# A change to a kernel

A Trainium2 kernel in Tile. Each change is traced through the code before it is run; then its result is given, and at the end why.

## The inputs

From the reference program:

~~~python
D_MODEL = 1024
BATCH = 1
SEQ = 256
DEPTH = 1
CHUNK = 64
CONV_DIM = D_MODEL
CONV_WIDTH = 31
GLA_HEADS = 4
GLA_DK = D_MODEL // 2
GLA_DV = D_MODEL
GLA_HK = GLA_DK // GLA_HEADS
GLA_HV = GLA_DV // GLA_HEADS
GATE_RANK = 16
GATE_TAU = 16.0
N_GROUPS = 8
EXPERTS_PER_GROUP = 8
N_EXPERTS = N_GROUPS * EXPERTS_PER_GROUP
TOP_K = 2
D_EXPERT = D_MODEL // 2
MOE_BLOCK = 128
LN_EPS = 1e-5
RMS_EPS = 1e-6
DEEPNORM_ALPHA = (2.0 * DEPTH) ** 0.25
DEEPNORM_BETA = (8.0 * DEPTH) ** -0.25
IN_SPLITS = (CONV_DIM, CONV_DIM, GLA_DK, GLA_DK, GLA_DV, GLA_DV, GATE_RANK, D_MODEL, D_MODEL)
D_IN_PROJ = sum(IN_SPLITS)
PLE_DIM = 256
EPS = 1e-6
LRU_WIDTH = 1024
LRU_BLOCKS = 8
LRU_BLOCK = LRU_WIDTH // LRU_BLOCKS
LRU_CONV = 4
LRU_C = 8.0
N_HEADS = 8
HEAD_DIM = 128
N_KV_HEADS = 2
GROUP = N_HEADS // N_KV_HEADS
ATTN_WIDTH = N_HEADS * HEAD_DIM
KV_WIDTH = N_KV_HEADS * HEAD_DIM
IDX_HEADS = 8
IDX_DIM = 64
TOPK_MAX = 256
Q_BLOCK = 128
N_BUCKETS = 32
MAX_DISTANCE = 128
D_FF = 3072
def setup_inputs(seed=0):
    out = dict(first_inputs(seed))
    for name, value in second_inputs(seed + 1).items():
        if name != "x":
            out[name + "_2"] = value
    return out
def setup_inputs(seed=0):
    import zlib
    import numpy as np
    out = dict(_drawn_inputs(seed))
    spreads = {}
    factors = {'b_in': 3.885,
     'conv_b': 3.681,
     'conv_ln_g': 2.86,
     'conv_ln_b': 5.34,
     'b_conv_out': 4.132,
     'b_gate_up': 3.554,
     'gla_norm_g': 3.708,
     'b_router_group': 6.873,
     'b_router_expert': 7.423,
     'lru_conv_b_2': 4.165,
     'lru_ba_2': 64.0,
     'lru_bx_2': 43.147,
     'q_norm_2': 8.0,
     'k_norm_2': 8.0,
     'ffn_conv_b_2': 8.0,
     'ple_norm_2': 7.568}
    for name, (base, spread) in spreads.items():
        noise = np.random.default_rng([zlib.crc32(name.encode()), seed]).standard_normal(out[name].shape)
        drawn = base * np.exp(spread * noise) if base else spread * noise
        out[name] = __import__('jax').numpy.asarray(drawn.astype(out[name].dtype))
    for name, factor in factors.items():
        out[name] = (out[name] * factor).astype(out[name].dtype)
    return out
~~~

## The kernel

This version passes the check below. Parts that the changes do not touch are left out, as marked.

~~~python
import math
from contextlib import ExitStack
import numpy as np
import concourse.bass as bass
import concourse.tile as tile
from concourse import mybir
F32 = mybir.dt.float32
F32R = mybir.dt.float32r
I32 = mybir.dt.int32
U32 = mybir.dt.uint32
AF = mybir.ActivationFunctionType
ALU = mybir.AluOpType
AX = mybir.AxisListType
PSUM = bass.MemoryType.PSUM
T = 256
D = 1024
P = 128
KC = D // P
# ... lines 19 to 23 left out
N_EXP = 64
CAP = 32
# ... lines 26 to 84 left out
def layout(inp):
# ... lines 86 to 88 left out
    out["x"] = np.ascontiguousarray(x.reshape(NT, P, D).transpose(1, 0, 2)).reshape(P, NT * D)
    out["xT"] = np.ascontiguousarray(x.T.reshape(KC, P, T).transpose(1, 0, 2)).reshape(P, KC * T)
# ... lines 91 to 103 left out
    out["wsm"] = np.ascontiguousarray(wf.reshape(KC, P, -1).transpose(1, 0, 2)).reshape(P, -1)
# ... lines 105 to 109 left out
    wm = np.empty((N_EXP, 6, P, 2, 1024), np.float32)
    wm[:, 0:4, :, :, 0:512] = g["w1"][0].reshape(N_EXP, 4, 2, P, 512).transpose(0, 1, 3, 2, 4)
    wm[:, 0:4, :, :, 512:1024] = g["w3"][0].reshape(N_EXP, 4, 2, P, 512).transpose(0, 1, 3, 2, 4)
    wm[:, 4:6] = g["w2"][0].reshape(N_EXP, 4, P, 2, 512).transpose(0, 3, 2, 1, 4).reshape(N_EXP, 2, P, 2, 1024)
    out["wm"] = wm.reshape(N_EXP, 6, P, 2048)
# ... lines 115 to 125 left out
    out["wsm2"] = np.ascontiguousarray(w.reshape(KC, P, -1).transpose(1, 0, 2)).reshape(P, -1)
# ... lines 127 to 129 left out
    wp = g["w_ple_proj_2"][0].reshape(2, P, 2, 512).transpose(2, 1, 0, 3).reshape(2, P, D)
# ... lines 131 to 154 left out
class Builder:
    def __init__(self, tc, I, ctx, probe=None):
        self.tc, self.nc, self.I = tc, tc.nc, I
# ... lines 158 to 161 left out
        self.after, self.ready = None, []
        pool = lambda **k: ctx.enter_context(tc.tile_pool(**k))
        self.cpool = pool(name="cpool", bufs=1)
        self.ring = pool(name="ring", bufs=N_RING[0])
# ... lines 166 to 171 left out
        self.x1 = self.cpool.tile([P, NT, D], F32, tag="x1", name="x1")
        self.pa, self.pb = pool(name="pa", bufs=1), pool(name="pb", bufs=1)
        self.gain = self.cpool.tile([P, D], F32, tag="gain", name="gain")
# ... lines 175 to 177 left out
    def t(self, pool, shape, tag, dt=F32, bufs=None):
        kw = {} if bufs is None else {"bufs": bufs}
        return pool.tile(shape, dt, tag=tag, name=self.nm(tag), **kw)
# ... lines 181 to 295 left out
    def setup(self):
        nc, I = self.nc, self.I
# ... lines 298 to 300 left out
        self.xt = self.t(self.ring, [P, KC, T], "w")
        for h in range(2):
            hs = slice(4 * h, 4 * h + 4)
            nc.sync.dma_start(self.xt[:, hs, :], I["xT"].rearrange("p (k t) -> p k t", k=KC)[:, hs, :])
# ... lines 305 to 308 left out
        self.wsm = self.t(cp, [P, KC, 88], "wsm")
        self.rel = self.t(cp, [32, 8], "rel")
        nc.sync.dma_start(self.wsm, I["wsm"].rearrange("p (k c) -> p k c", k=KC))
# ... lines 312 to 317 left out
    def block1(self):
        nc, I, tc = self.nc, self.I, self.tc
        self.W, self.wi = I["w1"], 0
        ident = self.c("ident")
        with ExitStack() as es:
# ... lines 323 to 340 left out
            xh, xl = s8([P, KC, T], F32R), s8([P, KC, T], F32R)
# ... lines 342 to 357 left out
            def dec0():
                ps = self.ps()
                for k in range(KC):
                    nc.tensor.matmul(ps[:16, :T], self.wsm[:, k, 0:16], xtv[:, k, :], start=(k == 0), stop=(k == KC - 1))
# ... lines 362 to 388 left out
            acc = self.t(self.pa, [P, 8, T], "w")
# ... lines 390 to 398 left out
            pa = {}
            def ev_g(j, o):
                sg = e2([P, 2, T])
                for i in range(2):
                    m = 2 * j + i
                    nc.scalar.activation(sg[:, i, :], o[:, i, :], AF.Sigmoid, bias=self.v("b_g", m))
                    nc.vector.scalar_tensor_tensor(u[:, m, :], pa[j][:, i, :], self.v("b_a", m), sg[:, i, :], ALU.add, ALU.mult)
                self.bg += [lambda m=m, k=k: tap(m, k) for k in reversed(range(CW)) for m in (2 * j, 2 * j + 1)]
            for i in range(4):
                self.proj_T(1, xh, xl, pa.__setitem__, i)
# ... lines 409 to 519 left out
            self.early.append(self.load(I["wm"][0, 5], self.pa))
# ... lines 521 to 525 left out
            ln = self.t(s, [P, 2 * D], "w")
            for i, n in enumerate(("ln1_g", "ln1_b")):
                o, w = ROW[n]
                nc.sync.dma_start(ln[:, i * D:(i + 1) * D], I["row"][0:1, o:o + w].to_broadcast([P, w]))
# ... lines 530 to 537 left out
            def rbias0():
                ps = self.ps()
                for k in range(KC):
# ... lines 541 to 551 left out
            self.ln1 = st, ln[:, 0:D], ln[:, D:2 * D]
    def conv_norm(self, acc, s8, q4, g4, zs):
# ... lines 554 to 557 left out
        def n1():
# ... lines 559 to 561 left out
            nc.scalar.mul(mean, ps[:, :T], 1.0 / D)
# ... lines 563 to 572 left out
        def n3():
            for t in range(NT):
                rs = self.t(self.small, [P, 1], "crs")
                self.rpow(rs, pv[t][:, 0:1], 1.0 / D, LN_EPS)
# ... lines 577 to 591 left out
    def route(self, q, al, pool):
# ... lines 593 to 602 left out
        x1T = self.t(pool, [P, KC, T], "w")
# ... lines 604 to 608 left out
        for t in range(NT):
# ... lines 610 to 619 left out
            for k in range(KC):
                nc.tensor.matmul(ps[:, :72], x1T[:, k, ts], self.wsm[:, k, 16:88], start=(k == 0), stop=(k == KC - 1))
# ... lines 622 to 669 left out
        rk = self.rk
# ... lines 671 to 674 left out
        nc.vector.scalar_tensor_tensor(rk, ps[:, 0:128].rearrange("p (t e) -> p t e", t=NT), 1.0, ind, ALU.add, ALU.mult)
        nc.vector.tensor_scalar(rk, rk, -1.0, None, ALU.add)
# ... lines 677 to 688 left out
        for t in range(NT):
            spread(self.wt[:, t, :], e1, t)
# ... lines 691 to 695 left out
        self.probe("rk", rk)
        self.probe("wt", self.wt)
        return cnt
    def gather(self, G, xg, ne):
        nc = self.nc
        n = ne * CAP
        for k in range(KC):
# ... lines 703 to 706 left out
            eng(xg[:, k, :n], ps[:, :n])
    def expert(self, wts, xg, c0, ys, r0, q, last=False):
        nc = self.nc
        pa = self.ps()
        for k in range(KC):
            w = wts[k // 2][:, (k % 2) * 1024:(k % 2 + 1) * 1024]
            for j in range(4):
                nc.tensor.matmul(pa[j * 32:(j + 1) * 32, :256], xg[:, k, c0:c0 + CAP], w[:, j * 256:(j + 1) * 256],
                                 start=(k == 0), stop=(k == KC - 1), tile_position=(0, j * 32), skip_group_check=True)
        h = self.t(q, [64, 256], "h")
        nc.scalar.activation(h, pa[0:64, :256], AF.Silu)
        nc.vector.tensor_tensor(h, h, pa[64:128, :256], ALU.mult)
        pt = self.ps()
        for i in range(2):
            nc.tensor.transpose(pt[:, i * 64:(i + 1) * 64], h[:, i * P:(i + 1) * P], self.c("ident")[0:64, 0:64])
        hT = self.t(q, [P, 2, 2, CAP], "hT")
        nc.vector.tensor_copy(hT, pt[:, 0:128].rearrange("p (i a c) -> p i a c", i=2, a=2))
        for c in range(2):
            py = self.ps()
            for k in range(4):
                w = wts[4 + c][:, k * 512:(k + 1) * 512]
                for j in range(4):
                    nc.tensor.matmul(py[j * 32:(j + 1) * 32, :P], hT[:, k % 2, k // 2, :], w[:, j * P:(j + 1) * P],
                                     start=(k == 0), stop=(k == 3), tile_position=(0, j * 32), skip_group_check=True)
            if last:
                eng = nc.scalar.copy if c else nc.vector.tensor_copy
                eng(ys[:, c * P:(c + 1) * P], py[:, :P])
                continue
            for j in range(4):
                eng = nc.scalar.copy if j % 2 else nc.vector.tensor_copy
                eng(ys[r0:r0 + CAP, c * 512 + j * P:c * 512 + (j + 1) * P], py[j * 32:(j + 1) * 32, :P])
    def combine(self, WT, ys, rows=P):
        for t in range(NT):
            for c in range(2):
                self.nc.tensor.matmul(self.acc[t][c], WT[:rows, t * P:(t + 1) * P], ys[:rows, c * 512:(c + 1) * 512],
                                      start=False, stop=True, skip_group_check=True)
    def moe(self):
        nc, tc = self.nc, self.tc
        wm = self.I["wm"]
        with ExitStack() as es:
            es.enter_context(self.moe_ctx)
            pool = lambda **k: es.enter_context(tc.tile_pool(side="right", **k))
            q = pool(name="mq", bufs=2)
            s = pool(name="ms", bufs=1)
            self.rk = self.t(s, [P, NT, 64], "rk", bufs=1)
            self.wt = self.t(s, [P, NT, 64], "wt", bufs=1)
            r3 = es.enter_context(ExitStack())
            ring3 = r3.enter_context(tc.tile_pool(name="ring3", bufs=N_RING[2], side="right"))
            cnt = self.route(self.t(s, [P, D], "ys"), self.t(s, [P, NT, 4 * CAP], "W"), ring3)
            rk, wt = self.rk, self.wt
            iota = self.c("iota")
            turn = [self.s1, self.pb, self.s1, self.s1, self.g8, self.pa] + [self.ring2] * N_RING[1] + [self.g8] * 3 \
                + [self.s1] * 2 + [self.ring] * N_RING[0] + [ring3] * N_RING[2]
            self.nl = 6
            def load(src):
                if self.early:
                    return self.early.pop(0)
                pool = turn[self.nl % len(turn)]
                self.nl += 1
                return load(src) if pool is self.pb and self.rb is not None else self.load(src, pool)
            self.rb = None
            for g in range(16):
                gs = slice(g * 4, (g + 1) * 4)
                G = self.t(s, [P, NT, 4 * CAP], "G")
                W = self.t(s, [P, NT, 4 * CAP], "W")
                for t in range(NT):
                    Gv = G[:, t].rearrange("p (e c) -> p e c", c=CAP)
                    nc.vector.tensor_tensor(
                        Gv, iota[:, 0:CAP].rearrange("p (o c) -> p o c", o=1).to_broadcast([P, 4, CAP]),
                        rk[:, t, gs].rearrange("p (e o) -> p e o", o=1).to_broadcast([P, 4, CAP]), ALU.is_equal)
                    nc.vector.tensor_tensor(
                        W[:, t].rearrange("p (e c) -> p e c", c=CAP), Gv,
                        wt[:, t, gs].rearrange("p (e o) -> p e o", o=1).to_broadcast([P, 4, CAP]), ALU.mult)
                xg = self.t(s, [P, KC, 4 * CAP], "xg")
                self.gather(G, xg, 4)
                ps = self.ps()
                for t in range(NT):
                    nc.tensor.transpose(ps[:, t * P:(t + 1) * P], W[:, t, :], self.c("ident"))
                WT = self.t(s, [P, T], "WT")
                nc.scalar.copy(WT, ps[:, :T])
# ... lines 787 to 792 stand in the diff
                        lg, lb = lgb[:, 0:D], lgb[:, D:]
                        rows = self.spread_row(lg, "ln2_g") + self.spread_row(lb, "ln2_b")
                    if e == 62:
                        for f in rows:
                            f()
                    self.expert(wts, xg, i * CAP, ys, i * CAP, q)
                    if e == 1:
                        tabs = self.moe_rest_tables(cnt, s)
                    if e == E_BIAS:
                        self.rb = self.t(self.pb, [P, 8, T], "w")
# ... lines 803 to 810 stand in the diff
                for c in range(2):
                    self.ln_stats(st, t, c, self.acc[t][c])
            ss = self.t(self.small, [P, NT, 2], "rss")
            for t in range(NT):
                self.norm_end(self.x1[:, t, :], self.norm_gain(st, t, self.acc[t], self.x1[:, t, :], lg)[0], lb)
                for c in range(2):
                    self.sq_half(ss, t, c)
            self.probe("x2", self.x1)
            r3.close()
            return ss
    def moe_rest_tables(self, cnt, s):
        nc = self.nc
        f = lambda tag: self.t(s, [P, 64], tag, bufs=1)
        st, en = f("nbs"), f("nbe")
        w = self.t(s, [P, NT, 4 * CAP], "W")
        nb, tmp = w[:, 0, 0:64], w[:, 1, 0:64]
        nc.vector.tensor_scalar(nb, cnt, float(CAP), None, ALU.is_gt)
        for m in range(2, T // CAP):
            nc.vector.tensor_scalar(tmp, cnt, float(CAP * m), None, ALU.is_gt)
            nc.vector.tensor_tensor(nb, nb, tmp, ALU.add)
        nc.vector.tensor_tensor_scan(en, self.ones[:, 0:64], nb, 0.0, ALU.mult, ALU.add)
        nc.vector.tensor_tensor(st, en, nb, ALU.subtract)
        tot = self.t(s, [P, 1], "ntot", I32, bufs=1)
        nc.vector.tensor_copy(tot, en[:, 63:64])
        jc = self.t(s, [P, 1], "jc", bufs=1)
        nc.vector.memset(jc, 0.0)
        return st, en, tot, jc
    def moe_rest(self, tabs, rk, wt, s, q):
        nc, tc = self.nc, self.tc
        st, en, tot, jc = tabs
        iota = self.c("iota")
        total = nc.values_load(tot[0:1, 0:1], min_val=0, max_val=N_BLK)
        with tc.If(total > 0):
            with tc.For_i(0, total, 1):
                S = self.t(s, [P, 64], "rS", bufs=1)
                a = self.t(s, [P, 64], "ra", bufs=1)
                nc.vector.tensor_scalar(S, st, jc, None, ALU.is_le)
                nc.vector.tensor_scalar(a, en, jc, None, ALU.is_gt)
                nc.vector.tensor_tensor(S, S, a, ALU.mult)
                ef = self.t(s, [P, 2], "ref", bufs=1)
                ei = self.t(s, [P, 1], "rei", I32, bufs=1)
                nc.vector.tensor_tensor(a, S, iota, ALU.mult)
                nc.vector.tensor_reduce(ef[:, 0:1], a, AX.X, ALU.add)
                nc.vector.tensor_copy(ei, ef[:, 0:1])
                nc.vector.tensor_scalar(a, st, jc, -1.0, ALU.subtract, ALU.mult)
                nc.vector.scalar_tensor_tensor(a, a, 1.0, S, ALU.add, ALU.mult)
                nc.vector.tensor_reduce(ef[:, 1:2], a, AX.X, ALU.add)
                nc.vector.tensor_scalar(ef[:, 1:2], ef[:, 1:2], float(CAP), None, ALU.mult)
                G = self.t(s, [P, NT, CAP], "rG", bufs=1)
                Wr = self.t(s, [P, NT, CAP], "rW", bufs=1)
                rw = self.t(s, [P, NT, 2], "rrw", bufs=1)
                for t in range(NT):
                    for i, src in enumerate((rk, wt)):
                        nc.vector.tensor_tensor(a, S, src[:, t, :], ALU.mult)
                        nc.vector.tensor_reduce(rw[:, t, i:i + 1], a, AX.X, ALU.add)
                    nc.vector.tensor_tensor(rw[:, t, 0:1], rw[:, t, 0:1], ef[:, 1:2], ALU.subtract)
                    nc.vector.tensor_scalar(G[:, t, :], iota[:, 0:CAP], rw[:, t, 0:1], None, ALU.is_equal)
                    nc.vector.tensor_scalar(Wr[:, t, :], G[:, t, :], rw[:, t, 1:2], None, ALU.mult)
                nc.vector.tensor_scalar(jc, jc, 1.0, None, ALU.add)
# ... lines 870 to 882 stand in the diff
    def early_bias(self, j0, n, rel):
        nc = self.nc
        o, _ = CON["buck"]
        ps = self.ps()
        for i in range(n):
            j = j0 + i
            x = 127 - j if j < 128 else 127 + 128 - (j - 128)
            nc.tensor.matmul(ps[:, i * 8:(i + 1) * 8], self.con[0:32, o + x:o + x + P], rel, start=True, stop=True)
        nc.vector.tensor_copy(self.rb[:, :, j0:j0 + n], ps[:, :n * 8].rearrange("p (j h) -> p h j", h=8))
    def sq_half(self, ss, t, c):
        j = self.ps()
        self.nc.scalar.activation(j, self.x1[:, t, c * 512:(c + 1) * 512], AF.Square, scale=D ** -0.5, accum_out=ss[:, t, c:c + 1])
    def rms_T(self, ss, s8, q):
        nc = self.nc
        hi, lo = s8([P, KC, T], F32R), s8([P, KC, T], F32R)
        rs = self.t(self.small, [P, NT], "rrs")
        for t in range(NT):
            m = self.t(self.small, [P, 1], "rms")
            nc.vector.tensor_scalar(m, ss[:, t, 0:1], ss[:, t, 1:2], RMS_EPS, ALU.add, ALU.add)
            nc.gpsimd.tensor_tensor(rs[:, t:t + 1], m, self.mhalf[:, :1], ALU.pow)
        for t in range(NT):
            xs = self.t(q, [P, D], "q", bufs=self.nq)
            for b in range(2):
                bs = slice(b * 512, (b + 1) * 512)
                nc.vector.scalar_tensor_tensor(xs[:, bs], self.x1[:, t, bs], rs[:, t:t + 1], self.gain[:, bs], ALU.mult, ALU.mult)
                ps = self.ps()
                for i in range(4):
                    f = 4 * b + i
                    nc.tensor.transpose(ps[:, i * P:(i + 1) * P], xs[:, f * P:(f + 1) * P], self.c("ident"))
                r = self.split_psum(hi[:, 4 * b:4 * b + 4, t * P:(t + 1) * P], lo[:, 4 * b:4 * b + 4, t * P:(t + 1) * P],
                                ps.rearrange("p (i t) -> p i t", i=4))
        return hi, lo, r
    def softplus_neg(self, out, lam):
        nc = self.nc
        f = lambda tag: self.t(self.small, [P, 8], tag)
        a, e, y, y2, z = f("sp1"), f("sp2"), f("sp3"), f("sp4"), f("sp5")
        nc.scalar.activation(a, lam, AF.Abs)
        nc.scalar.activation(e, a, AF.Exp, scale=-1.0)
        nc.vector.tensor_scalar(y, e, 2.0, None, ALU.add)
        nc.vector.reciprocal(y, y)
        nc.vector.tensor_tensor(y, y, e, ALU.mult)
        nc.vector.tensor_tensor(y2, y, y, ALU.mult)
        nc.vector.memset(z, 1.0 / 19.0)
        for k in (17, 15, 13, 11, 9, 7, 5, 3, 1):
            nc.vector.tensor_tensor(z, z, y2, ALU.mult)
            nc.vector.tensor_scalar(z, z, 1.0 / k, None, ALU.add)
        nc.vector.scalar_tensor_tensor(z, z, 2.0, y, ALU.mult, ALU.mult)
        nc.vector.tensor_scalar(a, lam, -1.0, 0.0, ALU.mult, ALU.max)
        nc.vector.tensor_tensor(out, z, a, ALU.add)
    def ple(self, c):
        nc = self.nc
        w = self.t(self.ring, [P, 2048], "w")
        nc.sync.dma_start(w[:, 0:1536], self.I["wpp"][c])
        pss = []
        for t in range(NT):
            pss.append(self.ps())
            for k in range(2):
                nc.tensor.matmul(pss[t], w[:, D + k * T + t * P:D + k * T + (t + 1) * P], w[:, k * 512:(k + 1) * 512],
                                 start=(k == 0), stop=(k == 1))
        return pss
    def block2(self, out, ss):
        nc, I, tc = self.nc, self.I, self.tc
        self.W, self.wi = I["w2"], 0
        x = self.x1
        ident = self.c("ident")
        def q4(shape, dt=F32):
            return self.t(qp, shape, "q", dt)
        with ExitStack() as es:
            self.hl = es.enter_context(tc.tile_pool(name="hl2", bufs=3))
            s = es.enter_context(tc.tile_pool(name="s2", bufs=6))
            inner = es.enter_context(ExitStack())
            qp = inner.enter_context(tc.tile_pool(name="q2", bufs=7))
            self.nq = 7
            def s8(shape, dt=F32):
                return self.t(s, shape, "s", dt)
            c8 = self.t(self.small, [P, 8], "c8", bufs=1)
            self.softplus_neg(c8, self.v("lam", 0, 8))
            nc8 = self.t(self.small, [P, 8], "nc8", bufs=1)
            nc.vector.tensor_scalar(nc8, c8, -8.0, None, ALU.mult)
            nc.vector.tensor_scalar(c8, c8, 8.0, None, ALU.mult)
# ... lines 963 to 965 left out
            at = inner.enter_context(tc.tile_pool(name="at", bufs=1))
# ... lines 967 to 1041 left out
            qT = self.t(self.pa, [P, 8, T], "w")
# ... lines 1043 to 1061 left out
            wsm2 = self.t(self.ring, [P, KC, 72], "w")
            nc.sync.dma_start(wsm2, I["wsm2"].rearrange("p (k c) -> p k c", k=KC))
            wsh, wsl = self.split(wsm2, [P, KC, 72], self.hl)
            kiT = self.t(at, [P, T], "kiT")
            ps = self.ps()
            for k in range(KC):
                nc.tensor.matmul(ps[0:72, :T], wsh[:, k, :], xh[:, k, :], start=(k == 0), stop=False)
                nc.tensor.matmul(ps[0:72, :T], wsh[:, k, :], xl[:, k, :], start=False, stop=False)
                nc.tensor.matmul(ps[0:72, :T], wsl[:, k, :], xh[:, k, :], start=False, stop=(k == KC - 1))
# ... lines 1071 to 1214 left out
            pp = self.t(self.pa, [P, NT, D], "w")
# ... lines 1216 to 1270 left out
def kernel(**inputs):
# ... lines 1272 to 1275 left out
    arrays, I = {}, {}
    for name, a in lay.items():
        arrays[f"in_{name}_dram"] = a
        I[name] = nc.dram_tensor(f"in_{name}_dram", a.shape, mybir.dt.from_np(a.dtype), kind="ExternalInput").ap()
    out = nc.dram_tensor("out_0_dram", (1, T, D), F32, kind="ExternalOutput").ap()
# ... lines 1281 to 1288 left out
~~~

## The check

Each version is built for the chip and then run in the instruction-level simulator with its race detector on. The run must end, and the outputs must be finite and agree with the reference within bounds. A version can fail by a data race, a semaphore race, a deadlock, NaN or inf, wrong values, a read of memory that it has not written, or a refusal by the build. The simulator fills memory that was never written with NaN and refuses most reads of bytes that still belong to an earlier tile. Tile gives a tile its slot at its first write; tiles of one tag take their slots in the order in which the code first writes them, while other ready work may be reordered; a deadlock over slots is found when the kernel is built.

## Change 1, to the kernel above

~~~diff
--- before.py
+++ after.py
@@ -787,6 +787,8 @@
                 ys = self.t(s, [P, D], "ys")
                 for i in range(4):
                     e = 4 * g + i
+                    if e == N_EXP - 1:
+                        self.moe_rest(tabs, rk, wt, s, q)
                     wts = [load(wm[e, j]) for j in range(6)]
                     if e == 60:
                         lgb = self.t(ring3, [P, 2048], "w")
@@ -803,8 +805,6 @@
                     j = N_BIAS * (e - E_BIAS)
                     if 0 <= j < T:
                         self.early_bias(j, min(N_BIAS, T - j), self.rel)
-                if g == 15:
-                    self.moe_rest(tabs, rk, wt, s, q)
                 self.combine(WT, ys)
             st = self.t(self.small, [P, NT, 2, 6], "bst", bufs=1)
             for t in range(NT):
@@ -870,13 +870,13 @@
                 e = nc.sync.value_load(ei[0:1, 0:1], min_val=0, max_val=N_EXP - 1)
                 wts = [self.load(self.I["wm"][bass.ds(e, 1), j].rearrange("o p c -> (o p) c"), self.s1 if j < 2 else self.g8)
                        for j in range(6)]
-                xg = self.t(s, [P, KC, 4 * CAP], "xg")
+                tail = self.t(self.pa, [P, 2048], "w")
+                ys, WT = tail[:, 0:D], tail[:, D:D + T]
+                xg = tail[:, D + T:D + 2 * T].rearrange("p (k c) -> p k c", k=KC)
                 self.gather(G, xg, 1)
                 ps = self.ps()
                 for t in range(NT):
                     nc.tensor.transpose(ps[0:CAP, t * P:(t + 1) * P], Wr[:, t, :], self.c("ident"))
-                tail = self.t(self.pa, [P, 2048], "w")
-                ys, WT = tail[:, 0:D], tail[:, D:D + T]
                 nc.vector.tensor_copy(WT[0:CAP, :], ps[0:CAP, :T])
                 self.expert(wts, xg, 0, ys, 0, q)
                 self.combine(WT, ys, CAP)
~~~

### Trace

1. The diff, in order.
 - Hunk 1: `self.moe_rest(tabs, rk, wt, s, q)` now runs inside the expert loop when `e == N_EXP - 1`, before expert 63's six `load` calls.
 - Hunk 2: the call after the four experts of `g == 15` goes. `combine(WT, ys)` of the group stays.
 - Hunk 3: in the rest loop `xg` is no longer a tile of tag "xg" in `s`. It is columns 1280:1536 of `tail` (pool `pa`, tag "w"), and `tail` is created before `gather`.

2. When does the call run? `e = 4 * g + i`; g=0, i=0 gives 0, g=7, i=2 gives 30, and g=15, i=3 gives 63. It runs once, after `self.expert` for 62. `tabs` was bound at `e == 1`, so the name exists. `st`, `en`, `tot`, `jc` have their own tags with `bufs=1`, all written in `moe_rest_tables`. Its scratch `w` of tag "W" is dead after `tot` is formed. Nothing in the printed lines rewrites the tables between e=1 and e=63.

3. Which tiles of group 15 now stay live over the rest loop? They are `xg` (expert 63 reads columns 96:128), `ys` (rows 0:96 written, 96:128 still to come) and `WT`. Suspicion: does the rest loop take a slot that one of them holds? The old line `xg = self.t(s, [P, KC, 4 * CAP], "xg")` would have competed with the live group `xg`; that is the line removed. The loop's tags in `s` are now rS, ra, ref, rei, rG, rW and rrw, none of them "xg", "ys" or "WT". Its local `ys` and `WT` are views of `tail`, bound inside `moe_rest`, so the caller's names are not replaced.

4. Layout of `tail`, [128, 2048] F32: `ys` 0:1024, `WT` 1024:1280, `xg` 1280:1536. The view has 256 columns and KC × CAP = 8 × 32 = 256, so `(k c)` with k=8 gives c=32. `gather(G, xg, 1)` has n=32 and writes `xg[:, k, :32]`: k=0 at 1280:1312, k=4 at 1408:1440, k=7 at 1504:1536. `expert` with `c0=0` reads exactly those. The regions are disjoint and end below 2048. The printed gather write covers all 128 partitions for every k, so no unwritten column is read. `WT[0:CAP, :]` and rows 0:32 of `ys` are written before `combine(WT, ys, CAP)`, which reads only rows 0:32. The dtype stays F32 for the matmul, as with the former tile.

5. Can `pa` deadlock? It appears in `turn`, so an expert up to 62 may have held it. Those weights are last read by their `expert` call, which precedes the rest loop in code. Expert 63's loads come after it, so a later `pa` load follows `tail` in first-write order and waits for its last reader, `combine`, which needs nothing from expert 63. Putting the gather write first rather than the `WT` copy only moves the first write earlier. This closes without a cycle.

6. Can `s1` or `g8` deadlock? The loop loads two tiles from `s1` and four from `g8`. No expert 63 weight exists yet, because `wts = [load(wm[e, j]) ...]` follows the call. Expert 62's readers are complete in code order. `lgb` lives in `ring3` and `self.rb` in `pb`; the loop uses neither. The direct `self.load` calls do not advance `self.nl`, so expert 63's pool choice is unchanged. The pool sizes and the body of `self.load`, with `self.after`, are left out; an ordering hook there cannot be checked.

7. PSUM: the rest's `combine` adds to `self.acc` with `start=False` before the group 15 combine instead of directly before it after expert 63. Both still precede `ln_stats`. The Trainium skill's PSUM page says that a matmul without `first_mm` adds where the bit is set; nothing in the move puts a new clear on those banks. Scratch banks come from `self.ps()`, and each use inside the loop is finished in its own iteration.

8. Values: the loop reads `rk`, `wt`, `st`, `en`, `jc`, `iota`, and `x1` through `gather`. `x1` is rewritten by `norm_end`, after the expert loop. Each overflow block adds the same product, only its position in the sum changes. A zero total skips the loop, and expert 63 goes on either way. `early_bias` writes `self.rb`, untouched by the loop.

9. Space: one use of an existing tag goes and none is added; no pool grows.

10. Weighing: no fault follows from the printed lines. The riskiest new access is expert 63's read of the group `xg` after the rest loop, and it closes by `xg = tail[:, D + T:D + 2 * T]`, which leaves tag "xg" alone. The remaining doubt is the unseen body of `load`. The forecast is a pass.

Verdict before the run: it passes the check (chance of passing: 85 in 100).

### Result

The version passed the check.

## Why change 1 passed

A near version deadlocked:

~~~text
DeadlockException: Deadlock detected!
Tile xg_1320_10059 (needed by I-9993, BassTileConditionalBlock from kernel.py::843) is waiting for a slot of tag 'xg' of pool 'ms' (bufs=1); all of that tag's slots are held by xg_1254_9640.
Tile w_1385_10423 (needed by I-10424, InstDMACopy from kernel.py::208) is waiting for a slot of tag 'w' of pool 'ring' (bufs=4); all of that tag's slots are held by w_1337_10184, w_1338_10186, w_1339_10188, w_1368_10369.
If the tiles on a line above must be live at the same time, raise bufs= for their tag or give some of them another tag.
  line 1281, in kernel: with tile.TileContext(nc) as tc, ExitStack() as ctx:
~~~

From that version to this one:

~~~diff
--- before.py
+++ after.py
@@ -871,11 +871,11 @@
                 wts = [self.load(self.I["wm"][bass.ds(e, 1), j].rearrange("o p c -> (o p) c"), self.s1 if j < 2 else self.g8)
                        for j in range(6)]
-                xg = self.t(s, [P, KC, 4 * CAP], "xg")
+                tail = self.t(self.pa, [P, 2048], "w")
+                ys, WT = tail[:, 0:D], tail[:, D:D + T]
+                xg = tail[:, D + T:D + 2 * T].rearrange("p (k c) -> p k c", k=KC)
                 self.gather(G, xg, 1)
                 ps = self.ps()
                 for t in range(NT):
                     nc.tensor.transpose(ps[0:CAP, t * P:(t + 1) * P], Wr[:, t, :], self.c("ident"))
-                tail = self.t(self.pa, [P, 2048], "w")
-                ys, WT = tail[:, 0:D], tail[:, D:D + T]
                 nc.vector.tensor_copy(WT[0:CAP, :], ps[0:CAP, :T])
                 self.expert(wts, xg, 0, ys, 0, q)
~~~

The place where it could most easily break is tag "xg" of pool `ms`, with bufs=1. Moving `moe_rest` ahead of expert 63 puts the rest loop between the group tile's write (`self.gather(G, xg, 4)`) and its last reader, `self.expert(wts, xg, i * CAP, ys, i * CAP, q)` for i=3.

In the near version the loop still asked for `self.t(s, [P, KC, 4 * CAP], "xg")`. Its message says xg_1320_10059, needed by a BassTileConditionalBlock (the `tc.If` block), waits for the only slot, held by xg_1254_9640. That holder is the group's tile: its release waits for expert 63, which the code writes after the loop. The message also lists a wait on tag 'w' of pool 'ring'; that this follows from the stuck block, through expert 63's loads, is likely but not named.

Here `xg = tail[:, D + T:D + 2 * T]` takes 256 columns of the `pa` tile that the loop already used, 8 × 32, beside `ys` at 0:1024 and `WT` at 1024:1280, so no slot of "xg" is requested. The message shows that tiles of one tag share its `bufs` slots; that a slot is freed only after its tile's last access is the rule behind it, which the message does not state. In the original kernel the call followed expert 63, so the group's `xg` was already finished with.

The trace in hindsight. The forecast was right. Step 3 decided it: it names the group `xg` as live for columns 96:128 and the removed tile as its competitor; step 4's column ranges recount correctly (1280:1536, last k at 1504:1536). Step 5 rests on the `pa` tile's earlier readers being done in code order, and step 6 on the left-out body of `load` and the pool sizes; the pass settles both for the build and the simulator, not for a chip. Step 6 did not take up pool 'ring', where the near version's second wait appeared; that pool is not used by the printed rest loop.

To carry over. When a block is moved between a tile's write and its last read, check every tag the block allocates against the tiles still live there: with bufs=1, a second tile of the same tag waits for a reader that comes after the block.
